# A change to a kernel

A Trainium2 kernel in Tile. Each change is traced through the code before it is run; then its result is given, and at the end why.

## The inputs

From the reference program:

~~~python
D_MODEL = 1024
BATCH = 1
SEQ = 512
DEPTH = 1
MEM_LEN = 256
FOX_HEADS = 8
FOX_HEAD_DIM = 64
DSA_HEADS = 8
DSA_HEAD_DIM = 64
IDX_HEADS = 8
IDX_DIM = 64
MEM_HEADS = 4
MEM_HEAD_DIM = 128
BRANCH_WIDTH = 512
N_BRANCHES = 3
D_FF = 2816
ROPE_THETA = 10000.0
Q_BLOCK = 128
TOPK_MAX = 256
EPS = 1e-6
SPLIT_SIZES = (
    BRANCH_WIDTH, BRANCH_WIDTH, BRANCH_WIDTH,
    FOX_HEADS,
    BRANCH_WIDTH, DSA_HEAD_DIM, DSA_HEAD_DIM,
    IDX_HEADS * IDX_DIM, IDX_DIM, IDX_HEADS,
    BRANCH_WIDTH,
    N_BRANCHES * D_MODEL,
)
SPLIT_POINTS = tuple(int(v) for v in np.cumsum(SPLIT_SIZES)[:-1])
D_IN = int(sum(SPLIT_SIZES))
D_MIX = D_MODEL
C_CONV = D_MIX // 2
C_POOL = D_MIX - C_CONV
CONV_HEADS = 8
CONV_WIDTH = 31
POOL_WINDOWS = (2, 4, 8, 16)
N_POOL_GROUPS = len(POOL_WINDOWS)
POOL_GROUP = C_POOL // N_POOL_GROUPS
D_IN_2 = 2 * C_CONV + C_POOL
D_FF_2 = ((8 * D_MODEL // 3 + 255) // 256) * 256
RMS_EPS = 1e-6
LN_EPS = 1e-5
_drawn_inputs = setup_inputs
def setup_inputs(seed=0):
    out = dict(first_inputs(seed))
    for name, value in second_inputs(seed + 1).items():
        if name != "x":
            out[name + "_2"] = value
    return out
def setup_inputs(seed=0):
    import zlib
    import numpy as np
    out = dict(_drawn_inputs(seed))
    spreads = {}
    factors = {'ffn1_norm': 4.72,
     'mix_norm': 4.511,
     'mem_norm': 8.0,
     'fox_q_norm': 8.0,
     'fox_k_norm': 8.0,
     'dsa_q_norm': 8.0,
     'dsa_k_norm': 8.0,
     'mem_q_norm': 8.0,
     'mem_k_norm': 8.0,
     'ffn2_norm': 6.614,
     'b_in_2': 38.186,
     'b_dw_2': 20.163,
     'ln_g_2': 84.683,
     'ln_b_2': 200.0,
     'g_mix_2': 8.0,
     's_pool_2': 8.0,
     'g_ffn_2': 8.0}
    for name, (base, spread) in spreads.items():
        noise = np.random.default_rng([zlib.crc32(name.encode()), seed]).standard_normal(out[name].shape)
        drawn = base * np.exp(spread * noise) if base else spread * noise
        out[name] = __import__('jax').numpy.asarray(drawn.astype(out[name].dtype))
    for name, factor in factors.items():
        out[name] = (out[name] * factor).astype(out[name].dtype)
    return out
~~~

## The kernel

This version passes the check below. Parts that the changes do not touch are left out, as marked.

~~~python
import heapq
from contextlib import ExitStack
import numpy as np
import concourse.bass as bass
import concourse.tile as tile
from concourse import mybir
from concourse._compat import with_exitstack
F32 = mybir.dt.float32
F32R = mybir.dt.float32r
BF = mybir.dt.bfloat16
I32 = mybir.dt.int32
AF = mybir.ActivationFunctionType
ALU = mybir.AluOpType
AX = mybir.AxisListType
P = 128
S = 512
NT = S // P
D = 1024
KB = D // P
FF = 2816
MEM = 256
EPS = 1e-6
LN_EPS = 1e-5
NEG = -1e30
FILL = -3.0e38
TAKEN = -3.3e38
KSEL = 128
CW = 31
RAW = 2
N_PE = 8
N_POOL = 5
DEPTH = 4
ORDER2 = (0, 5, 1, 4, 2, 3)
YB = 3
T2 = 2
RATIO = 1.05
CHUNKS = (8, 8, 6)
O_FQ, O_FK, O_FV, O_FF, O_DQ, O_DK, O_IQ, O_IK, O_MQ, O_G = (
    0, 512, 1024, 1536, 1544, 2056, 2184, 2696, 2768, 3280)
class Later:
    def __init__(self):
        self.now = 0.0
        self.queue = []
        self.n = 0
    def __call__(self, delay, fn, *a):
        self.n += 1
        heapq.heappush(self.queue, (self.now + delay, self.n, fn, a))
    def advance(self, c):
        end = self.now + (c or 0)
        while self.queue and self.queue[0][0] <= end:
            t, _, fn, a = heapq.heappop(self.queue)
            self.now = max(self.now, t)
            fn(*a)
        self.now = end
    def every(self, period, g):
        def go():
            if next(g, self) is not self:
                self(period, go)
        self(0, go)
    def settle(self):
        while self.queue:
            _, _, fn, a = heapq.heappop(self.queue)
            fn(*a)
later = Later()
class Parts:
    def __init__(self, tiles):
        self.tiles = tiles
    def __getitem__(self, ix):
        n = self.tiles[0].shape[1]
        return self.tiles[ix[1] // n][:, ix[1] % n]
def drain(g):
    for c in g:
        later.advance(c)
def ahead(g, time):
    while time > 0:
        c = next(g)
        later.advance(c)
        time -= c
def weave(main, fill, ratio):
    owed = 0.0
    for c in main:
        later.advance(c)
        owed += ratio * c
        while owed > 0 and fill is not None:
            t = next(fill, None)
            if t is None:
# ... lines 87 to 90 left out
            owed -= t
            later.advance(t)
    if fill is not None:
        drain(fill)
def chain(*gs):
    for g in gs:
        yield from g
@with_exitstack
def block_pair(ctx: ExitStack, tc: tile.TileContext, I, out, dbg=None):
    nc = tc.nc
    dbg = dbg or {}
    later.__init__()
    consts = ctx.enter_context(tc.tile_pool(name="consts", bufs=1))
    wpool = ctx.enter_context(tc.tile_pool(name="wpool", bufs=3))
    small = ctx.enter_context(tc.tile_pool(name="small", bufs=2))
    psum = ctx.enter_context(tc.tile_pool(name="psum", bufs=1, space=bass.MemoryType.PSUM))
    ctx.enter_context(tc.manual_schedule())
    W = {n: (I[n][0] if len(I[n].shape) > 1 else I[n]) for n in I}
    def bank(i, dtype=F32):
        return psum.tile([P, 512], dtype, name=f"bk{i}", tag=f"b{i}", bufs=1)
    def mm(o, l, r, start, stop):
        nc.tensor.matmul(o, l, r, start=start, stop=stop, skip_group_check=True)
    def act(o, i, f=AF.Copy, **k):
        nc.scalar.activation(o, i, f, **k)
    def tt(o, a, b, op, eng=None):
        (eng or nc.vector).tensor_tensor(out=o, in0=a, in1=b, op=op)
    def stt(o, a, s, b, op0, op1):
        nc.vector.scalar_tensor_tensor(o, a, s, b, op0=op0, op1=op1)
    def f(x):
        return x.bitcast(F32)
    plan = []
    def plan_cols(w, r0, nk, pieces, n):
        for s in range(0, nk, n):
            plan.append([(w, r0 + (s * P), min(n, nk - s), c0, cn) for c0, cn in pieces])
    def plan_T(w, r0, nk, c0, cols, n=4):
        for c in range(c0, c0 + cols, 256):
            plan_cols(w, r0, nk, [(c, 256)], n)
    for c in range(4):
        plan_T(W["w_mem_kv"], 0, KB, c * 256, 256)
    def plan_ffn(g, u, d, final=False):
        b0 = 0
        for n in CHUNKS:
            for j in range(b0, b0 + n, 2):
                plan_T(g, 0, KB, j * P, 256)
                plan_T(u, 0, KB, j * P, 256)
            if final and n == CHUNKS[-1]:
                plan_T(d, b0 * P, n - 2, 0, D)
                for c in (0, 512):
# ... lines 139 to 151 left out
    def plan_branch(b, c):
        plan_T(wi, 0, KB, O_G + b * D + c, 512)
        plan_T(W["w_branch"][b], 0, 4, c, 512)
# ... lines 155 to 162 left out
    plan_ffn(W["ffn2_w_gate"], W["ffn2_w_up"], W["ffn2_w_down"])
    for j in ORDER2:
        if j < 4:
            plan_cols(W["w_in_2"], 0, KB, [(512 + P * j, P), (P * j, P)], 4)
# ... lines 167 to 171 left out
    raws, parts = {}, {}
    lo_eng = [None]
    st = {"dma": 0, "prep": 0, "use": 0}
    def w_dma(i):
        t = wpool.tile([P, 4, 256], F32, name="raw", tag="raw", bufs=RAW)
        c = 0
        nk = plan[i][0][2]
        if plan[i][0][4] == 512:
            t = t.rearrange("p (a b) c -> p a (b c)", b=2)
        for w, r0, nk, c0, cn in plan[i]:
            nc.sync.dma_start(t[:, :nk, c:c + cn],
                              w[r0:r0 + nk * P, c0:c0 + cn].rearrange("(k p) c -> p k c", p=P))
            c += cn
        raws[i] = (t, nk, c)
    def w_prep(i):
        t, nk, c = raws.pop(i)
        hi = wpool.tile([P, 4, 256], F32R, name="whi", tag="whi", bufs=3)
        lo = wpool.tile([P, 4, 256], F32R, name="wlo", tag="wlo", bufs=3)
        if c == 512:
            hi = hi.rearrange("p (a b) c -> p a (b c)", b=2)
            lo = lo.rearrange("p (a b) c -> p a (b c)", b=2)
        act(hi[:, :nk, :c], t[:, :nk, :c])
        tt(lo[:, :nk, :c], t[:, :nk, :c], f(hi)[:, :nk, :c], ALU.subtract, lo_eng[0])
        parts[i] = (hi, lo)
    def w_ahead(n):
        while st["prep"] < min(st["use"] + n, len(plan)):
            if st["dma"] <= st["prep"]:
                w_dma(st["dma"])
                st["dma"] += 1
            w_prep(st["prep"])
            st["prep"] += 1
            while st["dma"] < min(st["prep"] + RAW, len(plan)):
                w_dma(st["dma"])
                st["dma"] += 1
    def w_next():
        w_ahead(3)
        r = parts.pop(st["use"])
        st["use"] += 1
        return r
    io = consts.tile([P, P], I32, name="io")
    nc.gpsimd.iota(io, pattern=[[1, P]], base=0, channel_multiplier=-1)
    ident = consts.tile([P, P], F32, name="ident")
    nc.vector.tensor_scalar(ident, io, 0.0, None, op0=ALU.is_equal)
    mhalf = consts.tile([P, 32], F32, name="mhalf")
    nc.gpsimd.memset(mhalf, -0.5)
    ones = consts.tile([P, P], F32, name="ones")
    nc.vector.memset(ones, 1.0)
    h = consts.tile([P, KB, S], F32, name="h")
    aH = consts.tile([P, KB, S], F32R, name="aH")
    aL = consts.tile([P, KB, S], F32R, name="aL")
    acc = consts.tile([P, S], F32, name="acc")
    R = consts.tile([P, S], F32, name="R")
    rt = consts.tile([P, NT], F32, name="rt")
    def rstd(o, s, n, eps, k):
        ms = small.tile([P, 32], F32, name="ms")
        nc.vector.tensor_scalar(ms[:, :k], s, 1.0 / n, eps, op0=ALU.mult, op1=ALU.add)
        nc.gpsimd.tensor_tensor(out=o, in0=ms[:, :k], in1=mhalf[:, :k], op=ALU.pow)
    kvx = tc.tile_pool(name="kv", bufs=1, side="right")
    kvp = kvx.__enter__()
    kmT = kvp.tile([P, 4, MEM], F32, name="kmT")
    vm = kvp.tile([P, 2, 512], F32, name="vm")
    pre = tc.tile_pool(name="pre", bufs=1)
    pp = pre.__enter__()
    memt = pp.tile([P, 2, D], F32, name="memt")
    xt = pp.tile([P, NT, D], F32, name="xt")
    rows0 = pp.tile([16, P], F32, name="rows0")
    rows1 = pp.tile([60, P], F32, name="rows1")
    rows2 = pp.tile([4 * CW, P], F32, name="rows2")
    col_of = {}
    def load_rows(t, names, eng, c):
        r = 0
        for n in names:
            k = W[n].shape[0] // P
            eng.dma_start(t[r:r + k], W[n].rearrange("(k p) -> k p", p=P))
            for i in range(k):
                col_of[n, i] = (c, r + i)
            r += k
    cols0 = consts.tile([P, 16], F32, name="cols0")
    cols = consts.tile([P, 60], F32, name="cols")
    wd = consts.tile([P, 4 * CW], F32, name="wd")
    def col(n, k):
        c, r = col_of[n, k]
        return c[:, r:r + 1]
# ... lines 255 to 262 left out
    load_rows(rows1, ("mix_norm", "ffn2_norm", "g_mix_2", "g_ffn_2", "b_in_2", "b_dw_2",
                      "ln_g_2", "ln_b_2", "s_pool_2"), nc.gpsimd, cols)
    nc.gpsimd.dma_start(rows2, W["w_dw_2"].rearrange("t (c p) -> (t c) p", p=P))
    def bcast_row(n, hd, pool):
        t = pool.tile([P, hd], F32, name=f"bc_{n}")
        nc.gpsimd.dma_start(t, bass.AP(tensor=W[n].tensor, offset=W[n].offset, ap=[[0, P], [1, hd]]))
        return t
    g_fq = bcast_row("fox_q_norm", 64, pp)
# ... lines 271 to 276 left out
    pos = consts.tile([P, NT], I32, name="pos")
    nc.gpsimd.dma_start(pos, I["positions"][0].rearrange("(t p) -> p t", p=P))
    bk = bank(7)
    nc.tensor.transpose(bk[:, :16], rows0, ident[:16, :16])
    nc.vector.tensor_copy(cols0, bk[:, :16])
    mH = pp.tile([P, KB, MEM], F32R, name="mH")
    mL = pp.tile([P, KB, MEM], F32R, name="mL")
# ... lines 284 to 289 left out
    for k in range(KB):
        s = mb[k // 2][:, (k % 2) * MEM:(k % 2 + 1) * MEM]
        act(mH[:, k], s, scale=col("mem_norm", k))
        stt(mL[:, k], s, col("mem_norm", k), f(mH)[:, k], ALU.mult, ALU.subtract)
    msq = pp.tile([P, D], F32, name="msq")
    mss = pp.tile([P, 8], F32, name="mss")
    mrt = consts.tile([P, 2], F32, name="mrt")
    def x_transpose():
        for k in range(KB):
# ... lines 299 to 301 left out
            act(aH[:, k], b, scale=col("ffn1_norm", k))
            stt(aL[:, k], b, col("ffn1_norm", k), f(aH)[:, k], ALU.mult, ALU.subtract)
            nc.vector.tensor_copy(h[:, k], b)
            if k == 3:
# ... lines 306 to 312 left out
    def tok_tile(name, bufs=1):
        return tok_pool[0].tile([P, NT, 256], F32, name=name, tag=name, bufs=bufs)
    def dense_tok(nk, lhs, ntok, ncol, banks, evac):
        nh = nk // 2
        bs = [bank(banks[i % len(banks)]) for i in range(ntok // 2)]
        for s in range(2):
            hi, lo = w_next()
            for t in range(ntok):
                o = bs[t // 2][:, (t % 2) * 256:(t % 2) * 256 + ncol]
                ts = slice(t * P, (t + 1) * P)
                for kk in range(nh):
                    k = s * nh + kk
                    mm(o, lhs[0][:, k, ts], hi[:, kk, :ncol], k == 0 and t % 2 == 0, False)
                    mm(o, lhs[0][:, k, ts], lo[:, kk, :ncol], False, False)
                    mm(o, lhs[1][:, k, ts], hi[:, kk, :ncol], False, k == nk - 1)
                if s and t % 2 == 1 and evac:
                    evac(t // 2, bs[t // 2].rearrange("p (t c) -> p t c", t=2))
                yield nh * 3 * 109
        return bs
    def norm_stages(xs, sqt, y, nt, nh, hd):
        n = nt * nh
        w = slice(0, nh * hd)
        rs = small.tile([P, 32], F32, name="rs")
        def a():
            act(sqt[:, :nt, w], xs[:, :nt, w], AF.Square)
        def b():
            ss = small.tile([P, 32], F32, name="ss")
            nc.vector.tensor_reduce(out=ss[:, :n].rearrange("p (t n) -> p t n", t=nt),
                                    in_=sqt[:, :nt, w].rearrange("p t (n d) -> p t n d", d=hd),
                                    op=ALU.add, axis=AX.X)
            rstd(rs[:, :n], ss[:, :n], hd, EPS, n)
        def c():
            rs3 = rs[:, :n].rearrange("p (t n) -> p t n", t=nt)
            tt(y[:, :nt, w].rearrange("p t (n d) -> p t n d", d=hd),
               xs[:, :nt, w].rearrange("p t (n d) -> p t n d", d=hd),
               rs3[:, :, :, None].to_broadcast([P, nt, nh, hd]), ALU.mult)
        return a, b, c
    def to_T(src, dst, nt, bk_i, eng, gain=None):
        b = bank(bk_i)
        for t in range(nt):
            nc.tensor.transpose(b[:, t * P:(t + 1) * P], src[t] if isinstance(src, list) else src[:, t], ident)
        if eng == "act":
            act(dst, b[:, :nt * P], scale=1.0 if gain is None else gain)
        elif gain is None:
            nc.vector.tensor_copy(dst, b[:, :nt * P])
        else:
            nc.vector.tensor_scalar(dst, b[:, :nt * P], gain, None, op0=ALU.mult)
# ... lines 360 to 362 left out
            def ev(i, b, c=c, xs=xs):
                for t in range(2):
                    dst = xs[:, t] if c < 2 else vm[:, t, (c - 2) * 256:(c - 1) * 256]
                    act(dst, b[:, t], scale=mrt[:, t:t + 1])
# ... lines 367 to 379 left out
                def fin(c=c, y=y):
                    for j in range(2):
                        to_T(y[:, :2, j * P:(j + 1) * P], kmT[:, 2 * c + j], 2, 6 + j, "act")
                later(8000, fin)
    gpair = pp.tile([P, 2, P], F32, name="gpair")
    gcols = consts.tile([P, 2], F32, name="gcols")
    gfx, gmx = gcols[:, 0:1], gcols[:, 1:2]
    def const_cols():
        b = bank(6)
        nc.tensor.transpose(b[:, :60], rows1, ident[:60, :60])
        nc.tensor.transpose(b[:, P:P + 4 * CW], rows2, ident[:4 * CW, :4 * CW])
        nc.vector.tensor_copy(cols, b[:, :60])
        nc.vector.tensor_copy(wd, b[:, P:P + 4 * CW])
    def gain_pairs():
        for e in range(2):
            stt(gpair[:, 0, e * 64:(e + 1) * 64], g_fq, 0.125, g_fk, ALU.mult, ALU.mult)
        stt(gpair[:, 1], g_mq, 128.0 ** -0.5, g_mk, ALU.mult, ALU.mult)
    def gain_cols():
        b = bank(7)
        for e in range(2):
            nc.tensor.transpose(b[:, e * P:(e + 1) * P], gpair[:, e], ident)
            nc.vector.tensor_copy(gcols[:, e:e + 1], b[:, e * P:e * P + 1])
# ... lines 402 to 406 left out
    identr = consts.tile([P, P], F32R, name="identr")
    act(identr, ident)
    identb = consts.tile([P, P], BF, name="identb")
    nc.vector.tensor_copy(identb, ident)
    tri = consts.tile([P, P], F32, name="tri")
    nc.vector.tensor_scalar(tri, io, 0.0, None, op0=ALU.is_ge)
    cmaskb = consts.tile([P, P], BF, name="cmaskb")
# ... lines 414 to 419 left out
    MAGIC = 1.5 * 2.0 ** 23
    cosd = consts.tile([P, NT, 32], F32, name="cosd")
    sind = consts.tile([P, NT, 2, 32], F32, name="sind")
    def rope_tables():
        with tc.tile_pool(name="rt", bufs=1) as rp:
            posf = rp.tile([P, NT], F32, name="posf")
            nc.vector.tensor_copy(posf, pos)
            inv = rp.tile([P, 32], F32, name="inv")
            for i in range(32):
                nc.gpsimd.memset(inv[:, i:i + 1], float(np.float32(10000.0 ** (-(2 * i) / 64))))
            ang = rp.tile([P, NT, 32], F32, name="ang")
            for t in range(NT):
                nc.vector.tensor_scalar(ang[:, t], inv, posf[:, t:t + 1], None, op0=ALU.mult)
            n = rp.tile([P, NT, 32], F32, name="n")
# ... lines 434 to 445 left out
    rope_tables()
    def dense_T(nk, rhs, outs, evac=None):
        n = min(4, nk) if nk != 6 else 3
        for s in range(nk // n):
            hi, lo = w_next()
            last = (s + 1) * n == nk
            groups = [range(n)] if not last or n <= 2 else [range(n - 2), range(n - 2, n)]
            for g in groups:
                for m in range(2):
                    for kk in g:
                        k = s * n + kk
                        cs = slice(m * P, (m + 1) * P)
                        mm(outs[m], hi[:, kk, cs], rhs[0][:, k], k == 0, False)
                        mm(outs[m], hi[:, kk, cs], rhs[1][:, k], False, False)
                        mm(outs[m], lo[:, kk, cs], rhs[0][:, k], False, k == nk - 1)
                        if kk % 2 and kk != g[-1]:
                            yield 2 * 3 * 216
                    if evac and k == nk - 1:
                        evac(m, outs[m])
                    yield (2 - len(g) % 2) * 3 * 216
    def stats_a():
        b = bank(6)
        for t in range(NT):
            mm(b[:, t:t + 1], acc[:, t * P:(t + 1) * P], ones[:, 0:1], True, True)
        rstd(rt, b[:, :NT], D, EPS, NT)
    def bcast_r(b):
        for t in range(NT):
            mm(b[:, t * P:(t + 1) * P], rt[:, t:t + 1].to_broadcast([P, P]), ident, True, True)
    def stats_b():
        b = bank(7)
        bcast_r(b)
        act(R, b)
    def h_add(m, b, scale, gain):
        stt(h[:, m], b, scale, h[:, m], ALU.mult, ALU.add)
        if gain is None:
            return
        act(aH[:, m], h[:, m], scale=col(gain, m))
        if m == 0:
            act(acc, h[:, m], AF.Square)
        else:
            sq = scratch[0]()
            act(sq, h[:, m], AF.Square)
            tt(acc, acc, sq, ALU.add, nc.gpsimd)
        stt(aL[:, m], h[:, m], col(gain, m), f(aH)[:, m], ALU.mult, ALU.subtract)
    bi = [0]
    scratch = [None]
    def next_banks(n=6):
        a = (bi[0] + 1) % n
        bi[0] = (bi[0] + 2) % n
        return a, bi[0]
    def rot(n=6):
        bi[0] = (bi[0] + 1) % n
        return bank(bi[0])
    def ffn(first, scale, gain, down=None, beside=None):
        with tc.tile_pool(name="ffn", bufs=2, reuse_waits="tile") as fp:
            b0 = 0
            scratch[0] = lambda: fp.tile([P, S], F32, name="t", tag="t", bufs=2)
            for ci, n in enumerate(CHUNKS):
                hH = fp.tile([P, 8, S], F32R, name="hH", bufs=1)
                hL = fp.tile([P, 8, S], F32R, name="hL", bufs=1)
                for j in range(0, n, 2):
                    G = [rot(), rot()]
                    drain(dense_T(KB, (aH, aL), G))
                    U = [rot(), rot()]
# ... lines 510 to 516 left out
                    for m in range(2):
                        t = fp.tile([P, S], F32, name="t", tag="t")
                        tt(t, G[m], R, ALU.mult)
                        s = fp.tile([P, S], F32, name="s")
                        act(s, t, AF.Silu)
                        p = fp.tile([P, S], F32, name="p")
# ... lines 523 to 525 left out
                    for m in range(2):
                        t = fp.tile([P, S], F32, name="t", tag="t")
# ... lines 528 to 548 left out
    with tc.tile_pool(name="mix", bufs=1, reuse_waits="tile") as mp:
        tok_pool[0] = mp
        scratch[0] = lambda: mp.tile([P, S], F32, name="sq", tag="p", bufs=4)
        def slot(i, shape, dtype, name):
            return mp.tile(shape, dtype, name=name, tag=f"s{i}")
        four = [P, 4, S]
        xd = mp.tile([P, NT, 208], F32, name="xd")
        dkT = mp.tile([P, S], F32, name="dkT")
        ikT = slot("D", [P, S], F32, "ikT")
        iqT = slot("A", four, F32, "iqT")
        work = [mp.tile([P, (t + 1) * P], F32, name=f"work{t}") for t in range(NT)]
        cosq = mp.tile([P, NT, 2, 32], F32, name="cosq")
        sinq = mp.tile([P, NT, 2, 32], F32, name="sinq")
        cosi = cosd[:, :, None, :].to_broadcast([P, NT, 2, 32])
        def ev_tok(dst):
            def ev(i, b):
                for t in range(2):
                    d = dst(2 * i + t)
                    act(d, b[:, t, :d.shape[-1]], scale=rt[:, 2 * i + t:2 * i + t + 1])
            return ev
        def rope_sin(y, tmp, nh, sn):
            y4 = y[:, :, :nh * 64].rearrange("p t (n e d) -> p t n e d", e=2, d=32)
            t4 = tmp[:, :, :nh * 64].rearrange("p t (n e d) -> p t n e d", e=2, d=32)
            for e in range(2):
                tt(t4[:, :, :, e], y4[:, :, :, 1 - e],
                   sn[:, :, e][:, :, None, :].to_broadcast([P, y.shape[1], nh, 32]), ALU.mult, nc.gpsimd)
        def rope_cos(y, o, nh, cs=None, hs=slice(0, NT)):
            n = y.shape[1]
            if cs is None:
                tt(o[:, :, :nh * 64].rearrange("p t (m d) -> p t m d", d=32),
                   y[:, :, :nh * 64].rearrange("p t (m d) -> p t m d", d=32),
                   cosd[:, hs][:, :, None, :].to_broadcast([P, n, nh * 2, 32]), ALU.mult)
            else:
                tt(o[:, :, :nh * 64].rearrange("p t (n d) -> p t n d", d=64),
                   y[:, :, :nh * 64].rearrange("p t (n d) -> p t n d", d=64),
                   cs.rearrange("p t e d -> p t (e d)")[:, :, None, :].to_broadcast([P, n, nh, 64]), ALU.mult)
        ready = {}
        def want(n, *cs):
            if not all((n, c) in ready for c in cs):
                print("early", n)
                later.settle()
        def proj_tok(name, dstT, c, gain, roped, nh=4, hd=64, norm=True, banks=(0, 1)):
            xs = tok_tile("xs")
            y = {}
            def half(i):
                hs = slice(2 * i, 2 * i + 2)
                x2 = xs[:, hs]
                def y2():
                    if i not in y:
                        y[i] = mp.tile([P, 2, 256], F32, name="y", tag="yh", bufs=YB)
                    return y[i]
                def tmp():
                    return mp.tile([P, 2, 256], F32, name="t2", tag="t2", bufs=T2)
                if norm:
                    fns = []
                    def na():
                        fns.extend(norm_stages(x2, tmp(), y2(), 2, nh, hd))
                        fns[0]()
# ... lines 607 to 615 left out
                    def ra():
                        tm.append(tmp())
                        rope_sin(src(), tm[0], 4, (sinq if q else sind)[:, hs])
                    def rb():
                        rope_cos(src(), y2(), 4, cosq[:, hs] if q else None, hs)
                    def rc():
                        tt(y2(), y2(), tm[0], ALU.add)
# ... lines 623 to 628 left out
            def ev(i, b):
                ev_tok(lambda t: xs[:, t])(i, b)
                dl["d"] = half(i)
            def fin(j=0):
                to_T([y[t // 2][:, t % 2, j * P:(j + 1) * P] for t in range(NT)], dstT[:, 2 * c + j], NT, 5, "act" if j else "dve", gain)
                if j == 0:
                    later(1300, fin, 1)
                else:
                    ready[name, c] = True
            yield from dense_tok(KB, (aH, aL), NT, 256, banks, ev)
            later(dl["d"] + 2000, fin)
        c_t = mp.tile([P, NT, 8], F32, name="c_t")
        iw = mp.tile([P, NT, 8], F32, name="iw")
# ... lines 642 to 645 left out
            def ev():
                for i in range(2):
                    ev_tok(lambda t: xd[:, t])(i, bs[i].rearrange("p (t c) -> p t c", t=2))
# ... lines 649 to 655 left out
        sm8 = lambda n: small.tile([P, NT, 8], F32, name=n, bufs=1)
        lf = sm8("lf")
        def d1():
            d["tm"] = mp.tile([P, NT, 64], F32, name="dsq", tag="p", bufs=4)
# ... lines 660 to 673 left out
        def d2():
            d["y"] = mp.tile([P, NT, P], F32, name="dy", tag="p", bufs=4)
            ss = small.tile([P, 32], F32, name="ss")
            nc.vector.tensor_reduce(out=ss[:, :NT], in_=d["tm"], op=ALU.add, axis=AX.X)
            d["rs"] = small.tile([P, 32], F32, name="rs")
# ... lines 679 to 691 left out
        def d3():
            tt(d["ll"], d["ll"], d["dd"], ALU.add)
            nc.vector.tensor_scalar(lf, d["fz"], 0.0, None, op0=ALU.min)
            tt(lf, lf, d["ll"], ALU.subtract)
            y = d["y"]
            tt(y[:, :, :64], xd[:, :, 0:64], d["rs"][:, :NT, None].to_broadcast([P, NT, 64]), ALU.mult)
            tt(y[:, :, :64], y[:, :, :64], g_dk[:, None, :].to_broadcast([P, NT, 64]), ALU.mult)
            d["z"] = mp.tile([P, NT, P], F32, name="dz", tag="p", bufs=4)
            rope_sin(y, d["z"], 2, sind)
        def d4():
            y = d["y"]
            rope_cos(y, y, 2)
            tt(y, y, d["z"], ALU.add)
            d["zz"] = mp.tile([P, 2, NT, P], F32, name="dzz", tag="PT")
            z2 = y.rearrange("p t (n d) -> p t n d", d=64)
            for e in range(2):
                nc.vector.tensor_copy(d["zz"][:, e].rearrange("p t (r d) -> p t r d", d=64),
                                      z2[:, :, e:e + 1].to_broadcast([P, NT, 2, 64]))
        def d5():
            to_T(d["zz"][:, 0], dkT, NT, 4, "act")
            to_T(d["zz"][:, 1], ikT, NT, 5, "dve")
            b = bank(7)
            for t in range(NT):
                for s in range(t + 1):
                    mm(b[:, t * 8:(t + 1) * 8], tri if s == t else ones, lf[:, s], s == 0, s == t)
            nc.vector.tensor_copy(c_t, b[:, :32].rearrange("p (t n) -> p t n", t=NT))
# ... lines 718 to 720 left out
        V = slot("B", [P, NT, 512], F32, "V")
        mqT = slot("C", four, F32, "mqT")
        def fox_v():
            for c in range(2):
                yield from dense_tok(KB, (aH, aL), NT, 256, (0, 1),
                                     ev_tok(lambda t: V[:, t, c * 256:(c + 1) * 256]))
        def mem_q():
            for c in range(2):
                yield from proj_tok("mq", mqT, c, gmx, None, nh=2, hd=128)
        def idx_units():
            for t in range(NT):
                n = (t + 1) * P
                for hd in range(8):
# ... lines 734 to 736 left out
                    rl = mp.tile([P, S], F32, name="rl", tag="p", bufs=4)
# ... lines 738 to 747 left out
        def topk():
            for i in range(KSEL // 8):
                m8 = [small.tile([P, 8], F32, name=f"m8{t}") for t in range(NT)]
# ... lines 751 to 766 left out
        def attention(*kinds):
            units = [(kind[1:], hd, t) for kind in kinds for hd in kind[0] for t in range(NT)]
            live = {}
            PT = {}
            def s0(i):
# ... lines 772 to 775 left out
                nm = small.tile([P, 1], F32, name="nm", bufs=4)
# ... lines 777 to 779 left out
                else:
                    pt = mp.tile([P, S], F32, name="pe", tag="p", bufs=4)
# ... lines 782 to 784 left out
            def s1(i):
                (nkeys, _, mx, _), hd, t = units[i]
                n = nkeys(t)
                b, nm = live[i]
                l = small.tile([P, 1], F32, name="l", bufs=4)
                pt = b if mx else mp.tile([P, S], F32, name="pe", tag="p", bufs=4)
                act(pt[:, :n], b[:, :n], AF.Exp, bias=nm, scale=-1.0 if mx else 1.0, accum_out=l)
                live[i] = (pt, l)
            def s2(i):
                pt, l = live[i]
                n = units[i][0][0](units[i][2])
                rl = small.tile([P, 1], F32, name="rl1", bufs=4)
                nc.vector.reciprocal(rl, l)
                nc.vector.tensor_scalar(pt[:, :n], pt[:, :n], rl, None, op0=ALU.mult)
            def s3(i):
                (nkeys, *_), hd, t = units[i]
                pt, l = live[i]
                nk = nkeys(t) // P
                b = bank(4)
                for k in range(nk):
                    nc.tensor.transpose(b[:, k * P:(k + 1) * P], pt[:, k * P:(k + 1) * P], ident)
                live[i] = b
            def s4(i):
                (nkeys, *_), hd, t = units[i]
                nk = nkeys(t) // P
                b = live.pop(i)
                if hd not in PT:
                    PT[hd] = mp.tile([P, NT, S], F32, name="PT", tag="PT")
                act(PT[hd][:, :nk, t * P:(t + 1) * P], b[:, :nk * P].rearrange("p (k q) -> p k q", k=nk))
            N = len(units)
# ... lines 815 to 830 left out
        def split_out(pair, b, oH, oL):
            act(oH[:, pair], b)
            tt(oL[:, pair], b, f(oH)[:, pair], ALU.subtract)
        obank = {}
        def causal_pv(val, fin):
            def pv(hd, PT):
                pair, s = divmod(hd, 2)
                if s == 0:
                    obank[pair] = bank(6 + pair % 2)
                b = obank[pair]
                for k in range(NT):
                    mm(b[s * 64:(s + 1) * 64, k * P:], val(hd, k), PT[:, k, k * P:], k == 0, k == NT - 1)
                if s == 1:
                    fin(pair, b)
            return pv
# ... lines 846 to 849 left out
        def fox_qk():
            for c in range(2):
                yield from proj_tok("fq", fqT, c, gfx, None)
                yield from proj_tok("fk", fkT, c, None, None)
        def mem_qk_mm(hd, t, o):
            mm(o, mqT[:, hd, t * P:(t + 1) * P], kmT[:, hd], True, True)
        def mem_pv(hd, PT):
            b = bank(6 + hd % 2)
            for k in range(2):
                mm(b, vm[:, k, hd * P:(hd + 1) * P], PT[:, k], k == 0, k == 1)
            split_out(hd, b, ocH, ocL)
# ... lines 861 to 869 left out
        def two_banks():
            if fill_banks[0]:
                return [bank(i) for i in fill_banks[0]]
            return [rot(4), rot(4)]
        def gate_cols(z):
            for c in range(2):
                def ev(m, b):
                    tt(z[:, 2 * c + m], b, R, ALU.mult)
                    act(z[:, 2 * c + m], z[:, 2 * c + m], AF.Tanh, scale=0.5)
                yield from dense_T(KB, (aH, aL), two_banks(), ev)
        def branch_cols(z, half, first, oH, oL, done=None):
            for c in range(2):
                def ev(m, b):
                    j = 2 * c + m
                    if first:
                        stt(merged[half][:, j], z[:, j], 1.0, b, ALU.add, ALU.mult)
                    else:
                        stt(z[:, j], z[:, j], 1.0, b, ALU.add, ALU.mult)
                        tt(merged[half][:, j], merged[half][:, j], z[:, j], ALU.add, nc.gpsimd)
                        if done:
                            later(2500, done, half, j)
                yield from dense_T(4, (oH, oL), two_banks(), ev)
        def branch_c():
            for half in range(2):
                z = slot("I", four, F32, "zc")
                yield from gate_cols(z)
                yield from branch_cols(z, half, True, ocH, ocL)
        kvx2 = tc.tile_pool(name="kv2", bufs=1, side="right", reuse_waits="tile")
        kp2 = kvx2.__enter__()
        aq = kp2.tile([P, 2, 2, S], F32R, name="aq")
        def fox_aug():
            tar = mp.tile([P, NT, 2, 2, P], F32R, name="tar", tag="PT")
            flat = tar.rearrange("p a b c d -> p (a b c d)")
            z = mp.tile([P, S], F32, name="zero", tag="p", bufs=4)
# ... lines 904 to 909 left out
            nl = small.tile([P, NT, 8], F32, name="nl")
            nc.vector.tensor_scalar(nl, c_t, -1.0, None, op0=ALU.mult)
            n4 = nl.rearrange("p t (s n) -> p t s n", s=2)
            for s in range(2):
                for q, src in ((0, c4), (1, n4)):
                    o = 0 if q == 0 else 2
                    act(v[:, :, q, s, :, o], src[:, :, s])
                    tt(v[:, :, q, s, :, o + 1], src[:, :, s], f(v[:, :, q, s, :, o]), ALU.subtract)
                    for e in range(2):
                        act(v[:, :, q, s, :, 2 - o + e], one[:, :, s])
            def fin():
                for q in range(2):
                    for s in range(2):
                        b = bank(6 + s, F32R)
                        for t in range(NT):
                            nc.tensor.transpose(b[:, t * P:(t + 1) * P], tar[:, t, q, s], identr)
                        act(aq[:, q, s], f(b))
                ready["aq", 0] = True
# ... lines 928 to 933 left out
        def fox_qk_mm(hd, t, o):
            r0 = (hd % 2) * 64
            n = (t + 1) * P
            qs = slice(t * P, n)
            a0 = 32 * (hd % 4)
            mm(o, fqT[r0:r0 + 64, hd // 2, qs], fkT[r0:r0 + 64, hd // 2, :n], True, False)
            mm(o, aq[a0:a0 + 4, 0, hd // 4, qs], aq[a0:a0 + 4, 1, hd // 4, :n], False, False)
            mm(o[:, t * P:], identb, cmaskb, False, True)
# ... lines 942 to 944 left out
        def dsa_q():
            for c in range(2):
                yield from proj_tok("dq", dqT, c, None, "q")
# ... lines 948 to 953 left out
        def fox_out(pair, b):
            act(oaF[:, pair], b)
            if pair == 3:
                oa.append(slot("B", four, F32R, "oaH"))
                oa.append(slot("F", four, F32R, "oaL"))
                for j in range(4):
                    act(oa[0][:, j], oaF[:, j])
                    tt(oa[1][:, j], oaF[:, j], f(oa[0])[:, j], ALU.subtract)
        def branch_a():
            yield from dsa_q()
            yield from gate_cols(za)
            while not oa:
                yield 0
            yield from branch_cols(za, 0, False, *oa)
            z = slot("E", four, F32, "za2")
            yield from gate_cols(z)
            yield from branch_cols(z, 1, False, *oa)
        def dsa_qk_mm(hd, t, o):
            r0 = (hd % 2) * 64
            n = (t + 1) * P
            if hd == 0 and t == 0:
                want("dq", 0, 1)
                drain(background)
            mm(o, dqT[r0:r0 + 64, hd // 2, t * P:n], dkT[r0:r0 + 64, :n], True, True)
        ob = []
        def dsa_out(pair, b):
            if pair == 0:
                ob.append(slot("G", four, F32R, "obH"))
                ob.append(slot("D", four, F32R, "obL"))
            split_out(pair, b, *ob)
# ... lines 984 to 992 left out
        def mg_split(half, j):
            if j == 0:
                mgH[half] = slot("BI"[half], four, F32R, f"mgH{half}")
                mgL[half] = slot("FH"[half], four, F32R, f"mgL{half}") if half == 0 else slot("E", four, F32R, "mgL1")
            act(mgH[half][:, j], merged[half][:, j])
            tt(mgL[half][:, j], merged[half][:, j], f(mgH[half])[:, j], ALU.subtract)
        for half in range(2):
            z = slot("E", four, F32, "zb") if half == 0 else mp.tile(four, F32, name="zb1", tag="PT")
# ... lines 1001 to 1008 left out
    T_PE, T_POOL = list(range(N_PE)), list(range(N_PE, N_PE + N_POOL))
    T_DVE = list(range(N_PE + N_POOL, CW))
    dgx = tc.tile_pool(name="dg", bufs=1, side="right", reuse_waits="tile")
    dgp = dgx.__enter__()
    dgH = dgp.tile([P, N_PE, 4, P], F32R, name="dgH")
    dgL = dgp.tile([P, N_PE, 4, P], F32R, name="dgL")
    wdh = dgp.tile([P, 4 * CW], F32R, name="wdh")
    act(wdh, wd)
    wdl = dgp.tile([P, 4 * CW], F32, name="wdl")
    tt(wdl, wd, f(wdh), ALU.subtract)
    def diagonals():
        n = 0
        for tap in T_PE:
            for j in range(4):
                c = tap * 4 + j
                act(dgH[:, tap, j], ident, scale=f(wdh)[:, c:c + 1])
                act(dgL[:, tap, j], ident, scale=wdl[:, c:c + 1])
                n += 1
                if n % 4 == 0:
                    yield
        yield
# ... lines 1030 to 1034 left out
    PADU, PADP = 32, 16
    with tc.tile_pool(name="b2", bufs=1, reuse_waits="tile") as bp:
        u = bp.tile([P, 4, PADU + S], F32, name="u")
        pz = bp.tile([P, 4, PADP + S], F32, name="pz", tag="pz")
        pa = bp.tile([P, 4, S], F32, name="pa")
        v = pa
        sgs, uhl = {}, {}
        nc.gpsimd.memset(u[:, :, :PADU], 0.0)
        nc.gpsimd.memset(pz[:, :, :PADP], 0.0)
        om = bp.tile([P, P], F32, name="om")
        nc.gpsimd.memset(om, 1.0 / 512)
        wp = bp.tile([P, 4, P], F32, name="wp", tag="pr", bufs=2)
        nc.sync.dma_start(wp, W["w_pool_2"].rearrange("n g h -> g n h"))
        wpH = bp.tile([P, 4, P], F32R, name="wpH")
        wpL = bp.tile([P, 4, P], F32R, name="wpL")
        act(wpH, wp)
        tt(wpL, wp, f(wpH), ALU.subtract)
        icf = bp.tile([P, 16], F32, name="icf")
        nc.gpsimd.iota(icf, pattern=[[1, 16]], base=1, channel_multiplier=0, allow_small_or_imprecise_dtypes=True)
        icnt = bp.tile([P, 4, 16], F32, name="icnt")
        for j, w in enumerate((2, 4, 8, 16)):
            nc.vector.tensor_scalar(icnt[:, j], icf, float(w), None, op0=ALU.min)
        nc.vector.reciprocal(icnt, icnt)
        tmp = lambda: bp.tile([P, S], F32, name="tb", tag="tb", bufs=3)
        convB = {}
        scratch[0] = tmp
        def win(t, j, tap):
            s0 = PADU - (CW - 1) + tap
            return t[:, j, s0:s0 + S]
        def wcol(tap, j):
            return wd[:, tap * 4 + j:tap * 4 + j + 1]
        def rot4():
            return rot(4)
        def u_ev(j, o):
            t = tmp()
            tt(t, o[0], R, ALU.mult)
            sg = bp.tile([P, S], F32, name="sg", tag="sgl", bufs=2)
            act(sg, t, AF.Sigmoid, bias=col("b_in_2", 4 + j))
            t = tmp()
            tt(t, o[1], R, ALU.mult)
            stt(u[:, j, PADU:], t, col("b_in_2", j), sg, ALU.add, ALU.mult)
            uhl[j] = bp.tile([P, 2, PADU + S], F32R, name="uhl", tag="uhl", bufs=2)
            act(uhl[j][:, 0], u[:, j])
            tt(uhl[j][:, 1], u[:, j], f(uhl[j])[:, 0], ALU.subtract)
        begun = set()
        def conv_pe(j):
            b = bank(4 + j % 2)
            uH, uL = uhl[j][:, 0], uhl[j][:, 1]
            for i, tap in enumerate(T_PE):
                s0 = PADU - (CW - 1) + tap
                mm(b, dgH[:, tap, j], uH[:, s0:s0 + S], i == 0, False)
                mm(b, dgH[:, tap, j], uL[:, s0:s0 + S], False, False)
                mm(b, dgL[:, tap, j], uH[:, s0:s0 + S], False, i == N_PE - 1)
            act(pa[:, j], b, AF.Identity, bias=col("b_dw_2", j))
            begun.add(j)
        def conv_pool():
            for j in range(4):
                while j not in begun:
                    yield
                for tap in T_POOL:
                    pr = bp.tile([P, S], F32, name="pr", tag="pr", bufs=2)
                    act(pr, win(u, j, tap), scale=wcol(tap, j))
                    tt(pa[:, j], pa[:, j], pr, ALU.add, nc.gpsimd)
                    yield
        def conv_dve():
            for j in range(4):
                while j not in uhl:
                    yield
                b = [bank(6), bank(7)]
                for i, tap in enumerate(T_DVE):
                    if i < 2:
                        nc.vector.tensor_scalar(b[i % 2], win(u, j, tap), wcol(tap, j), None, op0=ALU.mult)
                    else:
                        stt(b[i % 2], win(u, j, tap), wcol(tap, j), b[i % 2], ALU.mult, ALU.add)
                    yield
                while j not in begun:
                    yield
                for i in range(2):
                    tt(v[:, j], b[i], v[:, j], ALU.add)
                    yield
        def steps(g, n):
            for _ in range(n):
                next(g, None)
        def pool_ev(c, o):
            for m in range(2):
                j = 2 * c + m
                t = tmp()
                tt(t, o[m], R, ALU.mult)
                act(pz[:, j, PADP:], t, AF.Identity, bias=col("b_in_2", 8 + j))
        yp = [bp.tile([P, 4, S], F32R, name="ypH"), bp.tile([P, 4, S], F32R, name="ypL")]
        ys = {}
        def pool_mean(j):
            w = (2, 4, 8, 16)[j]
            cur = pz[:, j]
            sh = 1
            while sh < w:
                nx = bp.tile([P, PADP + S], F32, name="pw", tag="pw", bufs=2)
                lo = 2 * sh - 1
                tt(nx[:, lo:], cur[:, lo:], cur[:, lo - sh:PADP + S - sh], ALU.add, nc.gpsimd)
                cur = nx
                sh *= 2
            def fin():
                y = tmp()
                ct = bp.tile([P, 16], F32, name="ct", tag="ct", bufs=2)
                stt(y, cur[:, PADP:], 1.0 / w, pz[:, j, PADP:], ALU.mult, ALU.subtract)
                tt(ct, cur[:, PADP:PADP + 16], icnt[:, j], ALU.mult)
                tt(y[:, :16], ct, pz[:, j, PADP:PADP + 16], ALU.subtract)
                yy = bp.tile([P, 2, S], F32R, name="yy", tag="yy", bufs=2)
                yH, yL = yy[:, 0], yy[:, 1]
                act(yH, y)
                tt(yL, y, f(yH), ALU.subtract)
                ys[j] = yH, yL
                later(4000, pool_mm, j)
            later(1500 * {2: 1, 4: 2, 8: 3, 16: 4}[w], fin)
        def pool_mm(j):
            yH, yL = ys[j]
            b = bank(4 + j % 2)
            mm(b, wpH[:, j], yH, True, False)
            mm(b, wpH[:, j], yL, False, False)
            mm(b, wpL[:, j], yH, False, True)
            act(yp[0][:, j], b, scale=col("s_pool_2", j))
            stt(yp[1][:, j], b, col("s_pool_2", j), f(yp[0])[:, j], ALU.mult, ALU.subtract)
        cd, cp = conv_dve(), conv_pool()
        for i, j in enumerate(ORDER2):
            o1 = [rot4(), rot4()]
            g = dense_T(KB, (aH, aL), o1)
            if i == 0:
# ... lines 1162 to 1164 left out
                continue
            if i == 1:
                ahead(g, 5000)
                stats_b()
                u_ev(0, o0)
                later(5000, conv_pe, 0)
                later(5000, later.every, 750, cd)
                later(8500, later.every, 2500, cp)
            drain(g)
            if j < 4:
                u_ev(j, o1)
                later(7000, conv_pe, j)
            else:
                c = j - 4
                pool_ev(c, o1)
                for e in range(2):
                    later(1500 + 1500 * e, pool_mean, 2 * c + e)
        yc = [bp.tile([P, 4, S], F32R, name="ycH", tag="pz"), Parts([bp.tile([P, 2, S], F32R, name=f"ycL{i}", tag="uhl", bufs=2) for i in range(2)])]
        def ln_mean():
            b = bank(4)
            for j in range(4):
                mm(b, om, v[:, j], j == 0, j == 3)
            for j in range(4):
                tt(v[:, j], v[:, j], b, ALU.subtract)
                act(u[:, j, PADU:], v[:, j], AF.Square)
        def ln_var():
            b = bank(5)
            for j in range(4):
                for t in range(NT):
                    mm(b[:, t:t + 1], u[:, j, PADU + t * P:PADU + (t + 1) * P], ones[:, 0:1], j == 0 and t == 0, j == 3)
            rstd(rt, b[:, :NT], 512, LN_EPS, NT)
        def ln_out():
            b = bank(6)
            bcast_r(b)
            for j in range(4):
                tt(v[:, j], v[:, j], b, ALU.mult)
                t = tmp()
                act(t, v[:, j], AF.Silu, scale=col("ln_g_2", j), bias=col("ln_b_2", j))
                act(yc[0][:, j], t)
                tt(yc[1][:, j], t, f(yc[0])[:, j], ALU.subtract)
        def conv_end():
            drain(cp)
            drain(cd)
        later(12000, conv_end)
        later(13000, ln_mean)
        later(16500, ln_var)
        later(19500, ln_out)
        for c in range(4):
            drain(dense_T(4, yp, [rot4(), rot4()], lambda m, b: h_add(2 * c + m, b, 1.0, None)))
        later.settle()
        for c in range(4):
            drain(dense_T(4, yc, [rot4(), rot4()], lambda m, b: h_add(2 * c + m, b, 1.0, "g_ffn_2")))
    dgx.__exit__(None, None, None)
    if "h4" in dbg:
        nc.sync.dma_start(dbg["h4"], h)
    with tc.tile_pool(name="last", bufs=1, side="right", reuse_waits="tile") as lp:
        hr = lp.tile([P, NT, D], F32, name="hr")
        gf = lp.tile([P, D], F32, name="gf")
        nc.sync.dma_start(gf, bass.AP(tensor=W["g_final_2"].tensor, offset=W["g_final_2"].offset,
                                      ap=[[0, P], [1, D]]))
        def to_tok():
            stats_b()
            for k in range(KB):
                b = bank(6 + k % 2)
                for t in range(NT):
                    nc.tensor.transpose(b[:, t * P:(t + 1) * P], h[:, k, t * P:(t + 1) * P], ident)
                act(hr[:, :, k * P:(k + 1) * P], b.rearrange("p (t c) -> p t c", t=NT))
        def down(ci, n, hH, hL, lastc):
            if not lastc:
                for c in range(4):
                    def ev(i, b):
                        d = hr[:, 2 * i:2 * i + 2, c * 256:(c + 1) * 256]
                        tt(d, b, d, ALU.add)
                    drain(dense_tok(n, (hH, hL), NT, 256, next_banks(), ev))
                return
# ... lines 1240 to 1242 left out
            for c in range(4):
                hi, lo = w_next()
                for t in range(NT):
                    if c % 2 == 0:
# ... lines 1247 to 1249 left out
                    for k in range(n0):
                        mm(o, hH[:, k, ts], hi[:, k], k == 0 and c % 2 == 0, False)
                        mm(o, hH[:, k, ts], lo[:, k], False, False)
                        mm(o, hL[:, k, ts], hi[:, k], False, False)
            ws = [w_next(), w_next()]
            pend = []
            for t in range(NT):
                ts = slice(t * P, (t + 1) * P)
                fs = lp.tile([P, D], F32, name="fs", bufs=2)
                fss = small.tile([P, 2], F32, name="fss")
                frt = small.tile([P, 1], F32, name="frt")
                for a in range(2):
                    hi, lo = ws[a]
                    o = bs[t, a]
                    for k in range(2):
                        mm(o, hH[:, n0 + k, ts], hi[:, k], False, False)
                        mm(o, hH[:, n0 + k, ts], lo[:, k], False, False)
                        mm(o, hL[:, n0 + k, ts], hi[:, k], False, k == 1)
                    d = hr[:, t, a * 512:(a + 1) * 512]
                    tt(d, o, d, ALU.add)
                    act(fs[:, a * 512:(a + 1) * 512], d, AF.Square, accum_out=fss[:, a:a + 1])
                for fn in pend:
                    fn()
                tt(fss[:, 0:1], fss[:, 0:1], fss[:, 1:2], ALU.add)
                rstd(frt, fss[:, 0:1], D, EPS, 1)
                def fin(t=t, fs=fs, frt=frt):
                    for a in range(2):
                        cs = slice(a * 512, (a + 1) * 512)
                        stt(fs[:, cs], hr[:, t, cs], frt, gf[:, cs], ALU.mult, ALU.mult)
                        nc.sync.dma_start(out[0, t * P:(t + 1) * P, cs], fs[:, cs])
# ... lines 1280 to 1282 left out
_INS = ['x', 'mem', 'positions', 'ffn1_norm', 'ffn1_w_gate', 'ffn1_w_up', 'ffn1_w_down', 'mix_norm', 'mem_norm',
# ... lines 1284 to 1287 left out
_OUTS = [((1, 512, 1024), 'float32')]
def kernel(**inputs):
# ... lines 1290 to 1296 left out
    for name in _INS:
        a = _np.ascontiguousarray(inputs[name])
        arrays[f"in_{name}_dram"] = a
        args[name] = nc.dram_tensor(f"in_{name}_dram", a.shape, _mybir.dt.from_np(a.dtype),
                                    kind="ExternalInput").ap()
    outs = []
    for i, (shape, dtype) in enumerate(_OUTS):
        dt = _mybir.dt.from_np(_np.dtype(dtype))
        outs.append(nc.dram_tensor(f"out_{i}_dram", shape, dt, kind="ExternalOutput").ap())
    with _tile.TileContext(nc) as tc:
        block_pair(tc, args, outs[0])
    r = _run(nc, [arrays], core_ids=[0])
    got = tuple(r.results[0][f"out_{i}_dram"] for i in range(len(_OUTS)))
    return got[0]
~~~

## The check

Each version is built for the chip and then run in the instruction-level simulator with its race detector on. The run must end, and the outputs must be finite and agree with the reference within bounds. A version can fail by a data race, a semaphore race, a deadlock, NaN or inf, wrong values, a read of memory that it has not written, or a refusal by the build. The simulator fills memory that was never written with NaN and refuses most reads of bytes that still belong to an earlier tile. Tile gives a tile its slot at its first write; tiles of one tag take their slots in the order in which the code first writes them, while other ready work may be reordered; a deadlock over slots is found when the kernel is built.

## Change 1, to the kernel above

~~~diff
--- before.py
+++ after.py
@@ -30,7 +30,10 @@
 N_PE = 8
 N_POOL = 5
 DEPTH = 4
-ORDER2 = (0, 5, 1, 4, 2, 3)
+ORDER2 = (0, 1, 5, 2, 3, 4)
+PD, PP, PM, PE3 = 1000, 3000, 4000, 10400
+L2 = (5000, 9000, 12500, 17000)
+LO2 = 2
 YB = 3
 T2 = 2
 RATIO = 1.05
@@ -191,7 +194,8 @@
             hi = hi.rearrange("p (a b) c -> p a (b c)", b=2)
             lo = lo.rearrange("p (a b) c -> p a (b c)", b=2)
         act(hi[:, :nk, :c], t[:, :nk, :c])
-        tt(lo[:, :nk, :c], t[:, :nk, :c], f(hi)[:, :nk, :c], ALU.subtract, lo_eng[0])
+        eng = nc.gpsimd if lo_eng[0] and i % lo_eng[0] == 0 else None
+        tt(lo[:, :nk, :c], t[:, :nk, :c], f(hi)[:, :nk, :c], ALU.subtract, eng)
         parts[i] = (hi, lo)
     def w_ahead(n):
         while st["prep"] < min(st["use"] + n, len(plan)):
@@ -1056,7 +1060,7 @@
             nc.vector.tensor_scalar(icnt[:, j], icf, float(w), None, op0=ALU.min)
         nc.vector.reciprocal(icnt, icnt)
         tmp = lambda: bp.tile([P, S], F32, name="tb", tag="tb", bufs=3)
-        convB = {}
+        lo_eng[0] = LO2
         scratch[0] = tmp
         def win(t, j, tap):
             s0 = PADU - (CW - 1) + tap
@@ -1144,7 +1148,7 @@
                 act(yH, y)
                 tt(yL, y, f(yH), ALU.subtract)
                 ys[j] = yH, yL
-                later(4000, pool_mm, j)
+                later(PM, pool_mm, j)
             later(1500 * {2: 1, 4: 2, 8: 3, 16: 4}[w], fin)
         def pool_mm(j):
             yH, yL = ys[j]
@@ -1168,17 +1172,18 @@
                 stats_b()
                 u_ev(0, o0)
                 later(5000, conv_pe, 0)
-                later(5000, later.every, 750, cd)
-                later(8500, later.every, 2500, cp)
+                later(5000, later.every, PD, cd)
+                later(8500, later.every, PP, cp)
             drain(g)
             if j < 4:
                 u_ev(j, o1)
-                later(7000, conv_pe, j)
+                later(7000 if j < 3 else PE3, conv_pe, j)
             else:
                 c = j - 4
                 pool_ev(c, o1)
                 for e in range(2):
-                    later(1500 + 1500 * e, pool_mean, 2 * c + e)
+                    later(600 + 1500 * e, pool_mean, 2 * c + e)
+        later.advance(7000)
         yc = [bp.tile([P, 4, S], F32R, name="ycH", tag="pz"), Parts([bp.tile([P, 2, S], F32R, name=f"ycL{i}", tag="uhl", bufs=2) for i in range(2)])]
         def ln_mean():
             b = bank(4)
@@ -1205,15 +1210,16 @@
         def conv_end():
             drain(cp)
             drain(cd)
-        later(12000, conv_end)
-        later(13000, ln_mean)
-        later(16500, ln_var)
-        later(19500, ln_out)
+        later(L2[0], conv_end)
+        later(L2[1], ln_mean)
+        later(L2[2], ln_var)
+        later(L2[3], ln_out)
         for c in range(4):
             drain(dense_T(4, yp, [rot4(), rot4()], lambda m, b: h_add(2 * c + m, b, 1.0, None)))
         later.settle()
         for c in range(4):
             drain(dense_T(4, yc, [rot4(), rot4()], lambda m, b: h_add(2 * c + m, b, 1.0, "g_ffn_2")))
+    lo_eng[0] = None
     dgx.__exit__(None, None, None)
     if "h4" in dbg:
         nc.sync.dma_start(dbg["h4"], h)
~~~

### Trace

1. The diff in order.
 - Constants: `ORDER2` becomes `(0, 1, 5, 2, 3, 4)`. New names are `PD, PP, PM, PE3 = 1000, 3000, 4000, 10400`, `L2` and `LO2 = 2`.
 - `w_prep`: the subtraction into `lo` (tag `wlo`, 3 slots) goes to GpSimd when `lo_eng[0]` is set and divides `i`.
 - b2 block: `convB = {}` becomes `lo_eng[0] = LO2`.
 - `fin` in `pool_mean`: the delay of `pool_mm` is named `PM`, still 4000.
 - Loop: the periods of `cd` and `cp` become 1000 and 3000, `conv_pe(3)` is delayed by 10400, `pool_mean` is due at 600 + 1500e, and `later.advance(7000)` follows the loop. Among the tags touched: `uhl`, `pw`, `pr`, `yy`, `pz`. Banks: 0-7.
 - LayerNorm delays become `L2`, and `lo_eng[0]` is reset to None after the block.

2. Does the weight plan still match the new order? The plan is built by `for j in ORDER2:` and consumed by `for i, j in enumerate(ORDER2):`, so both follow the same tuple. `convB` has no other use in the printed lines.

3. Is the GpSimd `lo` legal? `t`, `hi` and `lo` are all SBUF tiles of `wpool`, and no PSUM operand is involved; the Trainium skill's PSUM page bars GpSimd from PSUM only. `lo_eng = [None]` is the only earlier setting printed, so `i % lo_eng[0]` sees the integer 2. Any setting in left-out lines is not visible.

4. A clock is needed for the emission order. `dense_T(KB, ...)` has n = 4 and two trips of s. Trip 0 has the group range(4): each m yields 1296 at kk = 1 and 1296 at the group's end, so 5184 in all. Trip 1 has two groups of two, four yields of 1296, again 5184. One call costs 10368. Time 0 is taken at the start of i = 1 (lines 1162 to 1164 are left out and only shift the origin).

5. i = 1, j = 1: `ahead(g, 5000)` takes four yields, to 5184. Then `u_ev(0, o0)` writes `uhl[0]`. `conv_pe(0)` is due at 10184, `cd` starts at 10184 and `cp` at 13684. The drain ends at 10368, so `conv_pe(0)` is emitted. `u_ev(1)` then writes `uhl[1]`, with `conv_pe(1)` due at 17368.

6. Does the third `uhl` tile arrive before the first has been read? i = 2 (j = 5) ends at 20736, after `conv_pe(1)`. i = 3 (j = 2) ends at 31104, and `u_ev(2)` takes the slot of `uhl[0]`, whose readers were emitted at 10184. i = 4 (j = 3) ends at 41472, and `u_ev(3)` takes the slot of `uhl[1]`, read at 17368. The two slots suffice; `conv_dve` reads `u`, which does not rotate.

7. Can the two slots of `pw` deadlock? After i = 2, `pool_mean(2)` runs at 21336 with three tiles (slots 0, 1, 0), and `pool_mean(3)` at 22836 with four (1, 0, 1, 0). Its second tile waits for `fin` of pool 2, due at 21336 + 4500 = 25836, which runs on VectorE. Anything GpSimd holds behind that add must not be needed by VectorE before that `fin`. The next `w_next` falls at 20736 + 5184 = 25920, after 25836, so no new GpSimd `lo` lies between. `cp` issues one `pr` at 25684, whose slot needs only older adds. The first `tt(v[:, j], b[i], v[:, j], ALU.add)` is 18 periods after 10184, at 28184, also later. No cycle is found here.

8. Banks 4 and 5 serve `conv_pe` and `pool_mm`, each evacuated inside the function that fills them. Banks 6 and 7 belong to `conv_dve` after `stats_b` has read bank 7 into `R`; `ln_out` takes bank 6 after `conv_end` has drained `cd`. Tile tracks these per bank tile.

9. i = 5, j = 4: the drain ends at 51840. `pool_ev(0, o1)` writes `pz[:, 0]` and `pz[:, 1]`. `pool_mean(0)` is due at 52440 and `pool_mean(1)` at 53940. `conv_pe(3)` is due at 41472 + 10400 = 51872. These two pool groups are now the last projection; before, group 4 was fourth and two more projections of 10368 followed it.

10. `later.advance(7000)` runs to 58840.
 - 51872: `conv_pe(3)`.
 - 52440: `pool_mean(0)`, w = 2, so its `fin` is due at 53940.
 - 53940: `pool_mean(1)`, w = 4, so its `fin` is due 3000 later at 56940; then `fin` of pool 0, which sets `pool_mm(0)` for 57940.
 - 56940: `fin` of pool 1, which sets `pool_mm(1)` for 60940.
 - 57940: `pool_mm(0)` writes `yp[0][:, 0]` and `yp[1][:, 0]`.
 At 58840 the heap still holds `pool_mm(1)`. Pools 2 and 3 were done at 29836 and 32836.

11. Is `yp[:, 1]` read before 60940? `dense_T(4, yp, ...)` has nk = 4, n = 4, a single trip, and groups `[range(n - 2), range(n - 2, n)]`, that is (0, 1) and (2, 3). For m = 0 it issues kk = 0 and then kk = 1: `mm(outs[m], hi[:, kk, cs], rhs[0][:, k], k == 0, False)` and its partners. The test `if kk % 2 and kk != g[-1]:` is false at kk = 1, since g[-1] is 1. The first yield is therefore reached only after both k have been issued.

12. Nothing advances the clock in between: `later(L2[0], conv_end)` and its siblings only push, and `drain` calls `later.advance(c)` after the yield. The matmuls on `yp[0][:, 1]` and `yp[1][:, 1]` are traced at 58840. After that yield the clock is 60136, so m = 1 reads k = 1 again; only the next advance, to 61432, reaches `pool_mm(1)`. Its `act(yp[0][:, j], b, scale=col("s_pool_2", j))` follows four groups of reads.

13. Does any dependency put the write first? Tile derives dependencies from accesses already traced. A read traced before the write has no writer to wait for, and the later write is ordered behind the read. The tiles have slots, since `pool_mm(2)` wrote part of them, but the columns of j = 1 were never written under this name: `yp` is filled only in `pool_mm`, column by column.

14. Remaining places. `conv_end` at 63840, `ln_mean` at 67840, `ln_var` at 71340 and `ln_out` at 75840 keep their order and fall inside the four calls ending at 79576, with `later.settle()` before `yc` is read. `ycH` shares tag `pz`, whose last reader `fin` of pool 1 is at 56940.

15. Weighing: slots, banks and operands hold on the printed lines. The certain fault is the early read of `yp[:, 1]`: the chain needs 2100 + 3000 + 4000 = 9100 and the advance gives 7000. It does not depend on any schedule or left-out line. The expectation is a refused read of SBUF bytes that were never written as `yp`, or that hold older data, before any wrong output could be compared.

Verdict before the run: it reads memory that it has not written, or goes out of bounds (chance of passing: 4 in 100).

### Result

The version read memory that it had not written, or went out of bounds.

~~~text
RuntimeError: Attempt to read data for sbuf tensor ypH_10673 (id: 1516) accessed memory that's potentially conflicting with
  - s_10350 (line 524, id: 1466)
  - t_10632 (line 506, id: 1505)
~~~

## Trying a fix

Steps 10 to 12 found this fault: `ypH_10673` is read in column 1 before `pool_mm(1)` writes it, over bytes once held by the ffn tiles `s_10350` and `t_10632`. The repair must trace that write first; lengthening `later.advance(7000)` does so and keeps the new order.

~~~diff
--- before.py
+++ after.py
@@ -1184,5 +1184,5 @@
                 for e in range(2):
                     later(600 + 1500 * e, pool_mean, 2 * c + e)
-        later.advance(7000)
+        later.advance(9500)
         yc = [bp.tile([P, 4, S], F32R, name="ycH", tag="pz"), Parts([bp.tile([P, 2, S], F32R, name=f"ycL{i}", tag="uhl", bufs=2) for i in range(2)])]
         def ln_mean():
~~~

The chain to `pool_mm(1)` needs 9100, so an advance of 9500 from 51840 reaches 61340, past 60940, and all four `yp` columns are traced first. The LayerNorm steps move along: `conv_end` falls at 66340 and `ln_out` at 78340, before the `yp` calls end at 82076. A slot deadlock around `pw` or the GpSimd `lo`, or a race hidden so far, remains possible but looks unlikely. Chance of passing: 87 in 100.

The patched version passed the check.

The run confirms that with all of `yp` traced before `dense_T(4, yp, ...)`, the check passes; the patched version was not run on a chip. The patch cures the fault and keeps `ORDER2` and every retimed delay. It gives up having the last pool work traced in among the `yp` projections. The margin is 400 over a chain of 9100, and the literal 9500 does not follow `PM`, so a larger delay could bring the read back.

## Why change 1 failed

The rule is from the code and the message: a read waits for a write only when the write is traced before the read. A callback still in the heap has written nothing that a traced read could wait for.

Before the change group 4 came fourth in `ORDER2`, so `pool_mm(1)` fell at 41104, well ahead of the loop's end at 51840, and no advance was needed.

A chip would be harmed (not run): the code lets the matmuls sum leftover bytes into `h`.

The trace in hindsight. The verdict before the run was right. Steps 9 to 12 decided it: 51840 at the loop's end, 58840 after the advance, 60940 for `pool_mm(1)`. Step 12's "four groups of reads" holds only where each set of three matmuls on one column counts as a group, with column 0 included. The clock goes 58840, 60136, 61432, so on column 1 two such sets, for m = 0 and m = 1 of the first `g`, come before the write: six matmuls. The other recounted numbers hold: 5184 per trip, 10368 per call, 63840 to 75840 for the LayerNorm events, 79576 at the end of the four calls. Step 4 sets the origin aside because the lines for i = 0 are left out; a shift of the origin changes no difference used here. The patched version leaves the code of steps 3, 6, 7 and 8 as it was and passes, so they hide no other fault on this check.

To carry over. When deferred callbacks write a tile and a change reorders the work or retimes the delays, add the delays that lead to each column's write to the clock at which they start, and compare the sum with the clock at that column's first read, since a read traced before its write is not ordered behind that write.
